# A change to a kernel

A Trainium2 kernel in Tile. Each change is traced through the code before it is run; then its result is given, and at the end why.

## The inputs

From the reference program:

~~~python
D_MODEL = 1024
BATCH = 1
SEQ = 1024
DEPTH = 2
EPS = 1e-6
ROPE_THETA = 10000.0
MASK_VALUE = -1e30
DN_HEADS = 4
DN_DK = 128
DN_DV = 128
DN_CONV = 4
DN_CHUNK = 64
SC_CHANNELS = 512
SC_CONV = 3
HG_HEADS = 4
HG_DK = 128
HG_DV = 128
HG_CHUNK = 64
SWA_PATTERNS = ((128, 1), (512, 4), (2048, 16))
SWA_HEADS = 4
SWA_DH = 128
FFN_HIDDEN = -(-8 * D_MODEL // (3 * 256)) * 256
DN_W = DN_HEADS * DN_DK
DN_VW = DN_HEADS * DN_DV
AB_SPLITS = (2 * DN_W + DN_VW, DN_VW, DN_HEADS, DN_HEADS, SC_CHANNELS, SC_CHANNELS, SC_CHANNELS)
AB_IN = sum(AB_SPLITS)
AB_OUT = DN_VW + SC_CHANNELS
HG_W = HG_HEADS * HG_DK
HG_VW = HG_HEADS * HG_DV
SWA_W = len(SWA_PATTERNS) * SWA_HEADS * SWA_DH
CD_SPLITS = (HG_W, HG_W, HG_VW, HG_VW, SWA_W, SWA_W, SWA_W)
CD_IN = sum(CD_SPLITS)
CD_OUT = HG_VW + SWA_HEADS * SWA_DH
N_EVEN = (DEPTH + 1) // 2
N_ODD = DEPTH // 2
kernel_name = 'hybrid_deltanet_shortconv_hgrn2_dilated_swa'
_drawn_inputs = setup_inputs
def setup_inputs(seed: int = 0) -> dict:
    key = jax.random.key(seed)
    keys = iter(jax.random.split(key, 24))
    f32 = jnp.float32
    def dense(shape, fan_in):
        return jax.random.normal(next(keys), shape, f32) * (fan_in ** -0.5)
    def gain(shape):
        return 1.0 + 0.02 * jax.random.normal(next(keys), shape, f32)
    x = jax.random.normal(next(keys), (BATCH, SEQ, D_MODEL), f32)
    norm_mix_g = gain((DEPTH, D_MODEL))
    norm_ffn_g = gain((DEPTH, D_MODEL))
    norm_final_g = gain((D_MODEL,))
    ab_w_in = dense((N_EVEN, D_MODEL, AB_IN), D_MODEL)
    dn_conv_w = dense((N_EVEN, DN_CONV, 2 * DN_W + DN_VW), DN_CONV)
    dn_a_log = jnp.log(jax.random.uniform(next(keys), (N_EVEN, DN_HEADS), f32, 1.0, 16.0))
    dt = jnp.exp(jax.random.uniform(next(keys), (N_EVEN, DN_HEADS), f32, math.log(1e-3), math.log(1e-1)))
    dn_dt_bias = dt + jnp.log(-jnp.expm1(-dt))
    dn_norm_g = gain((N_EVEN, DN_DV))
    sc_conv_w = dense((N_EVEN, SC_CONV, SC_CHANNELS), SC_CONV)
    ab_w_out = dense((N_EVEN, AB_OUT, D_MODEL), AB_OUT)
    cd_w_in = dense((N_ODD, D_MODEL, CD_IN), D_MODEL)
    hg_lower_bounds = 0.1 * jax.random.normal(next(keys), (N_ODD, HG_W), f32)
    hg_norm_g = gain((N_ODD, HG_DV))
    cd_w_out = dense((N_ODD, CD_OUT, D_MODEL), CD_OUT)
    ffn_w_gate = dense((DEPTH, D_MODEL, FFN_HIDDEN), D_MODEL)
    ffn_w_up = dense((DEPTH, D_MODEL, FFN_HIDDEN), D_MODEL)
    ffn_w_down = dense((DEPTH, FFN_HIDDEN, D_MODEL), FFN_HIDDEN)
    return {'x': x, 'norm_mix_g': norm_mix_g, 'norm_ffn_g': norm_ffn_g, 'norm_final_g': norm_final_g,
            'ab_w_in': ab_w_in, 'dn_conv_w': dn_conv_w, 'dn_a_log': dn_a_log, 'dn_dt_bias': dn_dt_bias,
            'dn_norm_g': dn_norm_g, 'sc_conv_w': sc_conv_w, 'ab_w_out': ab_w_out,
            'cd_w_in': cd_w_in, 'hg_lower_bounds': hg_lower_bounds, 'hg_norm_g': hg_norm_g,
            'cd_w_out': cd_w_out, 'ffn_w_gate': ffn_w_gate, 'ffn_w_up': ffn_w_up, 'ffn_w_down': ffn_w_down}
def setup_inputs(seed=0):
    import zlib
    import numpy as np
    out = dict(_drawn_inputs(seed))
    spreads = {}
    factors = {'norm_ffn_g': 3.262, 'norm_final_g': 2.998, 'dn_norm_g': 7.178, 'hg_norm_g': 8.0}
    for name, (base, spread) in spreads.items():
        noise = np.random.default_rng([zlib.crc32(name.encode()), seed]).standard_normal(out[name].shape)
        drawn = base * np.exp(spread * noise) if base else spread * noise
        out[name] = jnp.asarray(drawn.astype(out[name].dtype))
    for name, factor in factors.items():
        out[name] = (out[name] * factor).astype(out[name].dtype)
    return out
~~~

## The kernel

This version passes the check below. Parts that the changes do not touch are left out, as marked.

~~~python
from contextlib import ExitStack
import numpy as np
import concourse.bass as bass
import concourse.tile as tile
from concourse import mybir
from concourse._compat import with_exitstack
F32 = mybir.dt.float32
F32R = mybir.dt.float32r
I32 = mybir.dt.int32
AF = mybir.ActivationFunctionType
ALU = mybir.AluOpType
PSUM = bass.MemoryType.PSUM
DRAM = bass.MemoryType.DRAM
MULT, ADD, SUB, MAX, MIN = ALU.mult, ALU.add, ALU.subtract, ALU.max, ALU.min
P = 128
T_LEN = 1024
DM = 1024
KT = DM // P
NH = 2
HT = 512
ALL = slice(0, HT)
EPS = 1e-6
# ... lines 23 to 29 left out
R_MIX, R_FFN, R_FIN, R_CONV, R_SC, R_DNG, R_HGG, R_LB, R_ADT, R_END = 0, 16, 32, 40, 88, 100, 101, 102, 106, 114
# ... lines 31 to 41 left out
def hybrid_trunk_kernel(ctx: ExitStack, tc: tile.TileContext, x_t, w_all, w_down, w_ba, vecs, c_f, c_i, c_rope, out):
    nc = tc.nc
    V, S, G, T = nc.vector, nc.scalar, nc.gpsimd, nc.tensor
    dma = nc.sync.dma_start
# ... lines 46 to 76 left out
    def split(hi, lo, src, eng=V):
        S.copy(hi, src)
        eng.tensor_tensor(lo, src, hi.bitcast(F32), op=SUB)
    def unit():
        return ring.tile([P, 2, DM], F32R, tag="w", name="w", bufs=4)
    def wload(*names, ahead=0, halves=False):
        us = []
        for n in names:
            us.append(unit())
            raw = ring.tile([P, DM], F32, tag="raw", name="raw", bufs=2)
            with tc.high_priority(offset=ahead):
                dma(raw, w_all[W_AT[n]])
            for c in (slice(0, HT), slice(HT, DM)) if halves and len(us) == 1 else (slice(0, DM),):
                split(us[-1][:, 0, c], us[-1][:, 1, c], raw[:, c])
# ... lines 91 to 112 left out
    def quarter(pool_=None, name="hn"):
        p, n = (hnp, 8) if pool_ is None else (pool_, 6)
        return tuple(p.tile([P, KH, HT], F32R, tag="hn", name=name + "hl"[z], bufs=n) for z in range(2))
    hd = [[dr.tile([P, KT, HT], F32, name=f"hd{j}{i}") for i in range(NH)] for j in range(3)]
    cat = [[dr.tile([KT, P, HT], F32, name=f"cat{i}{j}") for j in range(NH)] for i in range(2)]
    class Trunk:
# ... lines 119 to 126 left out
        def begin(self, half, src, ds=range(KT)):
            self.h[half] = [self.hp.tile([P, KH, HT], F32, tag=f"h{half}{i}", name=f"h{half}{i}", bufs=1)
                            for i in range(2)]
            self.load(half, src, ds)
        def load(self, half, src, ds):
            for d in ds:
                dma(self.at(half, d), src[:, d, :])
        def at(self, half, d):
            return self.h[half][d // KH][:, d % KH, :]
        def piece(self, half, d, eng=None, cols=ALL, n=None, alone=True):
            n = d if n is None else n
            src = self.at(half, d)[:, cols]
# ... lines 139 to 150 left out
        def sums(self, half, cols=ALL, ahead=0):
# ... lines 152 to 162 left out
            with tc.high_priority(offset=ahead):
                V.tensor_scalar(rows, st[0:n * 32, 0:P], EPS, None, op0=ADD)
# ... lines 165 to 176 left out
        def rms_direct(self, half, cols):
# ... lines 178 to 185 left out
            V.tensor_scalar(v, st[:, 0:n], EPS, None, op0=ADD)
            return self.power(v)
        def spread(self, r):
            n = r.shape[1]
            pb = psm()[:, 0:n * P]
            for j in range(n):
                T.transpose(pb[:, j * P:(j + 1) * P], r[:, j:j + 1].to_broadcast([P, P]), ident)
            return pb
        def save(self, half, d, dst):
            dma(dst[:, d, :], self.at(half, d))
        def scale(self, half, row, pb, ks=range(KT)):
            for k in ks:
                h = self.at(half, k)
                V.scalar_tensor_tensor(h, h, vec[:, row + k:row + k + 1], pb, op0=MULT, op1=MULT)
        def norm(self, half, row, dg=None):
            pb = self.spread(self.rms(half) if dg is None else dg)
            hn = [quarter(), quarter()]
            for k in range(KT):
                self.scale(half, row, pb, (k,))
                split(hk(hn, 0, k), hk(hn, 1, k), self.at(half, k))
            return hn
    def splits(q, src, ks=((0, 2), (2, 4)), eng=V):
        for a, b in ks:
            split(q[0][:, a:b, :], q[1][:, a:b, :], src[:, a:b, :], eng)
    def norm_first(tr, row, dg):
        pb = tr.spread(dg)
        b11, b21 = quarter(), quarter()
        for i, q in enumerate((b11, b21)):
            for k in (0, 2):
                tr.scale(0, row, pb, range(i * KH + k, i * KH + k + 2))
                splits(q, tr.h[0][i], ((k, k + 2),))
        return b11, b21
    class Up:
# ... lines 219 to 230 left out
        def raw(self, kind, f, spare=False):
            t = self.left.tile([P, DM], F32, tag="spare", name="raw", bufs=1) if spare else \
                ring.tile([P, DM], F32, tag="raw", name="raw", bufs=2)
# ... lines 234 to 239 left out
        def part(self, f, src, left, right, later=None, u=None):
            u = u or self.take()
            c = slice(0 if left else HT, DM)
            if later:
                S.copy(u[:, 0, c], src[:, c])
                later(lambda: V.tensor_tensor(u[:, 1, c], src[:, c], u[:, 0, c].bitcast(F32), op=SUB))
            else:
                split(u[:, 0, c], u[:, 1, c], src[:, c])
# ... lines 248 to 253 left out
        def sums(self, a, b):
            s = self.left.tile([P, DM], F32, tag="s", name="ws", bufs=1)
            G.tensor_tensor(s[:, HT:], b[:, :HT], b[:, HT:], op=ADD)
            G.tensor_tensor(s[:, :HT], s[:, HT:], a[:, :HT], op=SUB)
            return s
        def sums_late(self, a, b, s):
            G.tensor_tensor(b[:, :HT], a[:, :HT], b[:, :HT], op=SUB)
            G.tensor_tensor(a[:, HT:], a[:, HT:], s[:, :HT], op=SUB)
# ... lines 262 to 279 left out
        def snap(self, f):
            g = self.g1[f] = self.gate()
            S.copy(g, self.x[f])
# ... lines 283 to 298 left out
        def p6(self, f, t2):
            self.prod(self.x[f], f, "s2", t2, first=False)
            s = self.u2[f] = self.kept(f < 3, "u2")
            S.copy(s, self.x[f])
        def p7(self, f, t3):
            self.prod(self.x[f], f, "s3", t3, first=False)
        def add22(self, f):
            c = self.c22[f] = self.kept(f >= 3, "c22")
            S.copy(c, self.x[f])
# ... lines 308 to 317 left out
        def end12(self, f, b22):
# ... lines 319 to 325 left out
            self.late.append(lambda: dma(self.hid[1, f], h))
            self.tiles[f].append(h)
# ... lines 328 to 337 left out
        def combine(self, f):
            g = f - NF // 2
            if g < 0:
                h0, h1 = self.tiles.pop(f)
                V.tensor_tensor(h0, h1, h0, op=SUB)
# ... lines 343 to 345 left out
            V.tensor_tensor(t2, h1, t2, op=SUB)
            V.tensor_tensor(t3, h1, t3, op=SUB)
            V.tensor_tensor(h0, h0, t2, op=SUB)
# ... lines 349 to 357 left out
        def block_sums(self):
            if self.block:
                c, a = self.block
                V.tensor_tensor(a[:, 3], a[:, 2], a[:, 3], op=ADD)
                V.tensor_tensor(a[:, 2], a[:, 0], a[:, 2], op=SUB)
                V.tensor_tensor(a[:, 0], a[:, 3], a[:, 0], op=SUB)
                V.tensor_tensor(a[:, 1], a[:, 1], a[:, 0], op=SUB)
                dma(self.sums_d.rearrange("s p n -> p s n")[:, :, c], a)
                self.block = None
        def prepared(self, f, src, left, right, u=None):
            todo = []
            self.part(f, src, left, right, todo.append, u)
            return todo[0]
        def run(self, tr, row, b11, b21, hx, close, left, right):
            E = mybir.EngineType
            with tc.manual_schedule(engines={E.PE, E.DVE, E.Activation, E.Pool}):
                b22, t3, t4 = self.turn(tr, row, b11, b21, hx, close, left, right)
# ... lines 375 to 426 left out
        def last_pair(self, b11, b21, b22, t1, t2, t3, t4, hx):
# ... lines 428 to 434 left out
                return ring.tile([P, DM], F32, tag="raw", name="raw", bufs=2)
            def ask(i, raw):
                n = min(2, NF // 2 - 2 * i)
                raws.append((raw.rearrange("p (f t) -> p f t", f=2)[:, 0:n], n))
                dma(raws[-1][0], self.hid[0, 2 * i:2 * i + n].rearrange("f p t -> p f t"))
            def operand(p=None):
                raw, n = raws.pop(0)
                q = (p or hnp).tile([P, KH, HT], F32R, tag="hn", name="hidq", bufs=6 if p else 8)
                split(q[:, 0:n, :], q[:, 2:2 + n, :], raw)
                self.lead.append(q)
            def ask_w(raw):
                i = len(self.lead_w) * DM
                dma(raw, w_down[self.layer][0, 0][:, i:i + DM])
                self.lead_w.append(raw)
            def weight(i):
                u = unit()
                split(u[:, 0, :], u[:, 1, :], self.lead_w[i])
# ... lines 452 to 496 left out
        def turn(self, tr, row, b11, b21, hx, close, left, right):
            def sub(eng, dst, x, y):
                eng.tensor_tensor(dst, x, y, op=SUB)
# ... lines 500 to 505 left out
            u0, g0 = (ring.tile([P, DM], F32, tag="raw", name="raw", bufs=2) for _ in range(2))
# ... lines 507 to 509 left out
            sub(V, sa[:, :HT], sa[:, HT:], ga[:, :HT])
            split(xu[:, 0, :], xu[:, 1, :], sa)
            self.named(1, xu, "s2", "s1")
            self.part_a(0, g0)
            self.part_a(1, ga)
            self.part_a(2, w2)
            s = self.sums(g0, u0)
            sub(G, u0[:, :HT], g0[:, :HT], u0[:, :HT])
# ... lines 518 to 528 stand in the diff
            self.p2(1, b21, psg())
            self.p1(2, b11)
            self.p2(2, b21, psm())
            tr.short.close()
            self.snaps = left("snaps")
            (a0, b0), (a1, b1) = tr.h[0], tr.h[1]
            lo, hi = slice(0, 2), slice(2, 4)
# ... lines 536 to 544 left out
            def high(t, src, cs=(lo, hi)):
                for c in cs:
                    S.copy(t[0][:, c, :], src[:, c, :])
# ... lines 548 to 550 left out
            tr.scale(1, row, pb, (0,))
            g = [self.snap(0)]
            low = self.prepared(0, u0, "s3", "a22")
            s = self.left.tile([P, DM], F32, tag="s", name="ws", bufs=1)
            sub(G, s[:, HT:], ga[:, HT:], sa[:, :HT])
            tr.scale(1, row, pb, (1, 2, 3))
            comb(t1, a0, a1, a0)
            low()
            u1 = self.raw("u", 1)
            tr.scale(1, row, pb, range(KH, KT))
            low = self.prepared(0, g0, None, "s4")
            low()
# ... lines 563 to 567 left out
            g.append(self.snap(1))
# ... lines 569 to 571 left out
            g.append(self.snap(2))
# ... lines 573 to 575 left out
            low = self.prepared(2, sa, "s2", "s1")
# ... lines 577 to 579 left out
            comb(t3, a1, b1, a1, low)
# ... lines 581 to 583 left out
            low = self.prepared(1, u1, "s3", "a22")
            comb(t4, b0, b0, a0, low)
# ... lines 586 to 595 left out
            us.append(self.take())
# ... lines 597 to 602 left out
            low = self.prepared(1, s, None, "s4", us[0])
            low()
            low = self.prepared(2, u2, "s3", "a22", us[1])
            low()
# ... lines 607 to 609 left out
            low = self.prepared(3, a, "a11", "a12")
            self.end(0, t4, b22)
            low()
# ... lines 613 to 617 left out
    class Local(Up):
# ... lines 619 to 638 left out
        def out(self, f, i, half, tile):
            d = self.qk[PAIRS[f]][i, :, half * HT:(half + 1) * HT]
            self.stores.append(lambda: dma(d, tile))
# ... lines 642 to 648 left out
        def silu2(self, f, half, d, x):
            th = self.right.tile([P, HT], F32, tag="sw", name="th", bufs=2)
            S.activation(th, x, AF.Tanh, scale=0.5)
# ... lines 652 to 655 left out
            self.adds.append(add)
        def bounds(self):
            e, s2 = self.lbe[:, 0:4], self.lbe[:, 4:8]
            raw = vec[:, R_LB:R_LB + 4]
            V.tensor_tensor(e, raw, raw, op=SUB)
# ... lines 661 to 663 left out
            V.tensor_tensor(self.lb, e, e, op=SUB)
            V.tensor_scalar(self.omlb, self.lb, -1.0, 1.0, op0=MULT, op1=ADD)
        def decay(self, f, step):
# ... lines 667 to 679 left out
            elif step == 2:
                S.activation(x, x, AF.Exp, scale=-1.0)
            elif step == 3:
                y, c = self.scratch("dy"), self.right.tile([P, HT], F32, tag="c", name="c", bufs=2)
                self.decays[u] += [y, c]
                S.activation(c, x, AF.Ln, scale=self.lb[:, h:h + 1], bias=1.0)
                S.activation(y, x, AF.Ln, scale=1.0, bias=1.0)
            else:
                y, c = self.decays[u][1:]
                if step == 4:
                    V.tensor_tensor(c, c, y, op=SUB)
                elif step == 5:
                    S.activation(y, y, AF.Exp, scale=-1.0)
                elif step == 6:
                    V.scalar_tensor_tensor(x, x, self.omlb[:, h:h + 1], y, op0=MULT, op1=MULT)
                    self.stores.append(lambda: dma(d[3], x))
                else:
                    V.tensor_tensor_scan(y, self.rmask, c, 0.0, op0=MULT, op1=ADD)
                    self.stores.append(lambda: dma(d[2], y))
# ... lines 699 to 701 left out
        def rope(self, f, i, half, src):
# ... lines 703 to 705 left out
            S.copy(sw[0:64], src[64:128])
            S.copy(sw[64:128], src[0:64])
# ... lines 708 to 718 left out
            self.adds.append(add)
        def copy22(self, f):
            c = self.c22[f] = self.right.tile([P, HT], F32, tag="c", name="c", bufs=2)
            S.copy(c, self.x[f])
# ... lines 723 to 771 left out
        def run(self, tr, row, b11, b21, hx, close, left, right):
# ... lines 773 to 775 left out
            with tc.manual_schedule(engines=engines):
                b22, t3, t4 = self.turn(tr, row, b11, b21, hx, close, left, right)
            t1, t2 = self.t12
            with tc.manual_schedule(engines=engines | {E.SP}):
# ... lines 780 to 786 left out
                split(self.lead_w[1][:, 0, :], self.lead_w[1][:, 1, :], self.lead_raw)
                for i, raw in enumerate(self.back):
                    c = slice(2 * i, 2 * i + 2)
                    split(t1[0][:, c, :], t1[1][:, c, :], raw.rearrange("p (k t) -> p k t", k=2))
# ... lines 791 to 797 left out
        def pair(self, f, last, b11, b21, b22, t1, t2, t3, t4):
# ... lines 799 to 807 left out
                        ring.tile([P, DM], F32, tag="raw", name="raw", bufs=2)]
# ... lines 809 to 837 left out
            if last:
                self.lead_w = [unit(), unit()]
                split(self.lead_w[0][:, 0, :], self.lead_w[0][:, 1, :], raws[0])
# ... lines 841 to 846 left out
                self.back = [ring.tile([P, DM], F32, tag="raw", name="raw", bufs=2) for _ in range(2)]
# ... lines 848 to 853 left out
        def early(self, hx):
            def sub(eng, dst, x, y):
                eng.tensor_tensor(dst, x, y, op=SUB)
            xa = hx.tile([P, 2, DM], F32, tag="hn", name="xa", bufs=6)
            xu = hx.tile([P, 2, DM], F32R, tag="hn", name="xu", bufs=6)
            u0, g0 = (ring.tile([P, DM], F32, tag="raw", name="raw", bufs=2) for _ in range(2))
# ... lines 860 to 869 left out
            split(xu[:, 0, :], xu[:, 1, :], sa)
            self.named(1, xu, "s2", "s1")
            low2 = self.prepared(2, w2, "a11", "a12")
            s = self.sums(g0, u0)
            sub(G, u0[:, :HT], g0[:, :HT], u0[:, :HT])
            sub(G, g0[:, HT:], g0[:, HT:], s[:, :HT])
            low = self.prepared(0, s, "s2", "s1")
            self.begun = ga, sa, w2, u0, g0, (low1, low, low2)
        def turn(self, tr, row, b11, b21, hx, close, left, right):
            def sub(eng, dst, x, y):
# ... lines 880 to 891 stand in the diff
            self.p2(1, b21, psg())
            self.p1(2, b11)
            self.p2(2, b21, psm())
            tr.short.close()
            self.snaps = left("snaps")
            (a0, b0), (a1, b1) = tr.h[0], tr.h[1]
            lo, hi = slice(0, 2), slice(2, 4)
            t1, b22 = quarter(name="t1"), quarter(name="b22")
            t2, t3, t4 = quarter(hx, "t2"), quarter(hx, "t3"), quarter(hx, "t4")
# ... lines 901 to 903 left out
                    sub(V, dst[:, c, :], x[:, c, :], y[:, c, :])
                    high(t, dst, (c,))
                    if c is lo:
                        between()
            def high(t, src, cs=(lo, hi)):
                for c in cs:
                    S.copy(t[0][:, c, :], src[:, c, :])
            def rest(t, src):
                for c in (lo, hi):
                    sub(V, t[1][:, c, :], src[:, c, :], t[0][:, c, :].bitcast(F32))
            tr.scale(1, row, pb, (0,))
            g = [self.snap(0)]
# ... lines 916 to 921 stand in the diff
            low()
            u1 = self.raw("u", 1)
            tr.scale(1, row, pb, range(KH, KT))
            low = self.prepared(0, g0, None, "s4")
            low()
            u2 = self.raw("u", 2)
            sub(G, u1[:, :HT], ga[:, :HT], u1[:, :HT])
# ... lines 929 to 931 left out
            g.append(self.snap(1))
# ... lines 933 to 935 left out
            g.append(self.snap(2))
# ... lines 937 to 939 left out
            low = self.prepared(2, sa, "s2", "s1")
# ... lines 941 to 943 left out
            comb(t3, a1, b1, a1, low)
# ... lines 945 to 947 left out
            low = self.prepared(1, u1, "s3", "a22")
            comb(t4, b0, b0, a0, low)
# ... lines 950 to 969 left out
            low = self.prepared(1, s, None, "s4", us)
            low()
# ... lines 972 to 991 left out
    def down(layer, up, tr, hx, hr, src, step, after):
# ... lines 993 to 996 left out
        def weights(src, n):
            w = unit()
            raw = ring.tile([P, DM], F32, tag="raw", name="raw", bufs=2)
            dma(raw[:, 0:n], src)
            split(w[:, 0, 0:n], w[:, 1, 0:n], raw[:, 0:n])
            return w
        def operand(src, i):
# ... lines 1004 to 1008 left out
            split(q[:, 0:n, :], q[:, 2:2 + n, :], raw[:, 0:n])
            return q
        def add(half, d, o, cols=ALL, done=True):
            h = tr.at(half, d)[:, cols]
# ... lines 1013 to 1016 left out
        def last(part, d):
            a, b = slice(0, HT // 2), slice(HT // 2, HT)
            with tc.manual_schedule(engines={mybir.EngineType.PE, mybir.EngineType.DVE}):
# ... lines 1020 to 1027 left out
                pb = tr.spread(r)
                part(ob, range(8, NK), b)
                scaled(1, a, pb, ((0, 2),))
                add(1, d, ob, b)
                scaled(1, a, pb, ((2, 4), (4, 6)))
                r = tr.rms_direct(1, b)
                scaled(1, a, pb, ((6, 8),))
# ... lines 1035 to 1052 left out
        for n, (w_src, _, banks, new, then) in enumerate(products):
            ops[n + 1] = []
            ws = {} if n else dict(enumerate(up.lead_w))
            def at(t):
                if t // 8 not in ws:
                    m = min(DM, ND - t // 8 * DM)
                    ws[t // 8] = weights(w_src[:, t // 8 * DM:t // 8 * DM + m], m)
                return ws[t // 8], slice(t % 8 * P, (t % 8 + 1) * P)
            rms = []
            for q in range(4):
                def part(o, ks, cols=ALL, first=new):
                    for k in ks:
                        w, c = at(q * NK + k)
# ... lines 1066 to 1069 left out
                        if t % 7 == 3 and t < 42 and n + 1 < len(products):
                            ops[n + 1].append(operand(products[n + 1][1], t // 7))
# ... lines 1072 to 1082 left out
                if n < 4 and q % 2 == 0:
                    tr.load(n // 2, src[n // 2], range(n % 2 * KH + q, n % 2 * KH + q + 2))
                then(q)
                if n == len(products) - 1:
                    if q == 0:
                        rms.append(tr.sums(0))
                    if q == 1:
                        step(1)
    def out_proj(name, cat_d, tr, src, order, half, hp, ahead=None):
        qs = {}
        for i, k in enumerate(order):
            if k // KH not in qs:
                qs[k // KH] = quarter()
            tag = ("m", "e4", "m", "e4", "oc", "e4", "t", "attn")[i]
# ... lines 1097 to 1100 left out
            else:
                f = hp.tile([P, 4, P], F32, tag=tag, name="cin", bufs=3 if tag == "e4" else 1)
                f = f.rearrange("p c t -> p (c t)")
            dma(f, cat_d[k])
            if layer and half and i == 7:
                G.tensor_copy(hk(qs, 0, k), f)
                G.tensor_tensor(hk(qs, 1, k), f, hk(qs, 0, k).bitcast(F32), op=SUB)
                continue
            split(hk(qs, 0, k), hk(qs, 1, k), f)
# ... lines 1110 to 1115 left out
        tr.begin(half, src)
        for d0, n in ((0, 4), (4, 2), (6, 2)) if layer and not half else ((0, 2), (2, 2), (4, 2), (6, 2)):
# ... lines 1118 to 1126 left out
            for i, o in enumerate(os_):
# ... lines 1128 to 1130 left out
                h = tr.at(half, d0 + i)
# ... lines 1132 to 1135 left out
    def mixer_ab(hn, rb, hp, tr, first, later, second, close, wba, steps):
# ... lines 1137 to 1140 left out
        scr_d = dr.tile([4, 8, P], F32, name="scr_d")
# ... lines 1142 to 1150 left out
        wqk, wvz = first
# ... lines 1152 to 1160 left out
        def ba_sum(half):
            o = psg()
            for k0 in (0, 4):
                for i in range(4):
                    T.matmul(o[i * 32:(i + 1) * 32, :], wba[:, k0 + i, :], tr.at(half, k0 + i), start=k0 == 0,
# ... lines 1166 to 1190 left out
        terms(1, ka, 0, 1)
        terms(1, ka, 1, 0)
        for ks in (kb[0:2], kb[2:4]):
            for i in range(2):
                terms(i, ks, 0, 0)
                terms(i, ks, 1, 0)
        for i in range(2):
# ... lines 1198 to 1213 stand in the diff
            early[0, which] = lead(o, 0)
        second(0, (2, 3))
        bat = ba_take(0, ob)
        early[0, 3] = proj(wk(wvz, 1), hn[0])
        ba_rows(0, bat)
        second(1)
        early[1, 0] = proj(wk(wqk, 0), hn[1])
# ... lines 1221 to 1228 left out
        with ExitStack() as es:
# ... lines 1230 to 1237 left out
            def scalars():
                with ExitStack() as e2:
# ... lines 1240 to 1245 left out
                    S.activation(t1, t1, AF.Exp, scale=-1.0)
# ... lines 1247 to 1250 left out
                    V.scalar_tensor_tensor(t1, t1, 0.0, t2, op0=MIN, op1=SUB)
# ... lines 1252 to 1266 left out
                    T.matmul(o[:, 0:32], tri, g2, start=True, stop=True)
                    T.matmul(o[:, 32:64], ones, g2, start=True, stop=True)
                    o3 = o[:, 0:64].rearrange("p (a c h) -> p a c h", a=2, c=8)
                    V.tensor_copy(sca["gc"], o3[:, 0])
                    V.tensor_copy(sca["gl"], o3[:, 1])
                    yield
                    o = psm()
# ... lines 1274 to 1281 stand in the diff
                    V.tensor_tensor(t2, sca["gl"], sca["gc"], op=SUB)
                    S.activation(sca["cu"], t2, AF.Exp)
                    S.activation(sca["gt"], sca["gl"], AF.Exp)
            def z_gate(h, half, w, o=None):
                o = o or proj(w, hn[half])
                sz = fil.tile([P, HT], F32, tag="zs", name="zs", bufs=2)
                V.scalar_tensor_tensor(sz, o, 0.5, rb[half], op0=MULT, op1=MULT)
                th = fil.tile([P, HT], F32, tag="zt", name="zt", bufs=2)
# ... lines 1290 to 1292 left out
            def short_conv(tick):
# ... lines 1294 to 1303 left out
                for hh in range(2):
                    wb = wload(("abg", 2 * hh), ("abg", 2 * hh + 1))
                    w = w or wgated(0)
                    for i in range(2):
# ... lines 1308 to 1310 left out
                        for half in range(NH):
                            oc = ticked(wk(w, 0), half)
                            t = fil.tile([P, HT], F32, tag="zt", name="gct", bufs=2)
# ... lines 1314 to 1336 left out
            if True:
                ap_ = ea.enter_context(pool("apool", side="right"))
                def at(tag, shape=(HT,), bufs=2, p=ap_):
                    return p.tile([P] + list(shape), F32, tag=tag, name=tag, bufs=bufs)
                def conv_silu(h, which, w, half, carry, d):
# ... lines 1342 to 1346 left out
                    a = at("cacc", p=fp)
                    row = R_CONV + which * 4 + h
                    for j in range(4):
                        src = xp[:, j:j + HT]
                        wj = vec[:, row + 12 * j:row + 12 * j + 1]
# ... lines 1352 to 1355 left out
                    th = at("cth", p=fp)
                    S.activation(th, a, AF.Tanh, scale=0.5)
                    V.scalar_tensor_tensor(d, th, 1.0, a, op0=ADD, op1=MULT)
                def chunk_mats(h, half, kk, v):
                    c0 = half * 4
                    cx = at("cx", (4, 5 * P), 2)
                    dma(scr_k[c0:c0 + 4, :, h, :].rearrange("c p e -> p c e"),
                        kk[:, 0, :].rearrange("p (c e) -> p c e", c=4))
                    n8 = at("n8", (8,))
                    for i, (src, at0) in enumerate(((kk[:, 0, :], 0), (v, P), (kk[:, 1, :], None))):
# ... lines 1366 to 1368 left out
                        if at0 is not None:
                            S.copy(cx[:, :, at0:at0 + P], o.rearrange("p (c d) -> p c d", c=4))
                        if at0 != P:
                            q2 = at("sqr")
# ... lines 1373 to 1375 left out
                    G.tensor_scalar(n8, n8, 4 * EPS, None, op0=ADD)
                    r8 = at("r8", (8,))
# ... lines 1378 to 1383 left out
                    bc = at("bc", (4, P))
                    dma(bc, scr_d[h:h + 1, c0:c0 + 4, :].to_broadcast([P, 4, P]))
                    dm = at("dm", (4, P))
                    for c in range(4):
                        V.scalar_tensor_tensor(dm[:, c, :], bc[:, c, :], sca["gc"][:, c0 + c, h:h + 1],
                                               turn, op0=SUB, op1=MULT)
                    S.activation(dm, dm, AF.Exp)
                    eg = at("eg", (4, P))
# ... lines 1392 to 1421 left out
                for u in range(8):
                    h, half = divmod(u, 2)
                    if half == 0:
                        wqk, wvz = first if h == 0 else (wload(("ab", h), ("ab", 4 + h)),
                                                         wload(("ab", 8 + h), ("ab", 12 + h)))
                        carry = at("carry", (3, 3), p=fp)
                    kk = at("kq", (2, HT), 3, fp)
                    v = at("vch", p=fp)
# ... lines 1430 to 1433 left out
                    conv_silu(h, 2, wk(wvz, 0), half, carry, v)
                    step(u, 2)
                    z_gate(h, half, wk(wvz, 1), early.pop((u, 3), None))
                    step(u, 3)
                    waiting.append((h, half, kk, v))
            def inverses():
# ... lines 1440 to 1453 left out
                with ExitStack() as e2:
# ... lines 1455 to 1470 left out
                    for j in range(31, 0, -1):
# ... lines 1472 to 1475 left out
                        V.tensor_tensor(y[:, 0:j, j:32], y[:, 0:j, j:32], tv, op=SUB)
# ... lines 1477 to 1483 left out
                    for i in range(2):
                        yts.append(xp_.tile([P, 4, P], F32, name=f"yt{i}"))
                        G.memset(yts[i], 0.0)
                        x64s.append(xp_.tile([64, 4, 64], F32, name=f"x64{i}"))
# ... lines 1488 to 1492 left out
            def delta(yd, xd, load_al, load_cx):
# ... lines 1494 to 1566 left out
                def values(c):
# ... lines 1568 to 1576 left out
                    S.copy(u, v4(pu))
# ... lines 1578 to 1590 left out
                def outputs(c):
# ... lines 1592 to 1603 left out
                    ss = us[c] = bt("ss", [4])
                    V.tensor_reduce(ss, oq, axis=mybir.AxisListType.X, op=ADD)
                def gated(c):
                    half, cc = divmod(c, 4)
                    ss = us[c]
                    rq = sca["rq"][:, c, :]
                    V.tensor_tensor(ss, ss, rq, op=MULT)
                    V.tensor_tensor(ss, ss, rq, op=MULT)
                    V.tensor_scalar(ss, ss, 1.0 / P, EPS, op0=MULT, op1=ADD)
                    rr = bt("rr", [4])
                    G.tensor_tensor(rr, ss, mhalf[:, 0:4], op=ALU.pow)
# ... lines 1615 to 1673 left out
    def mixer_cd(hn, hp, qkd, wv):
# ... lines 1675 to 1679 left out
        with ExitStack() as es:
            def tl(tag, shape=(HT,), bufs=1):
                return wp.tile([P] + list(shape), F32, tag=tag, name=tag, bufs=bufs)
            def hl(tag, shape=(HT,), bufs=1):
                return hp.tile([P] + list(shape), F32, tag=tag, name=tag, bufs=bufs)
# ... lines 1685 to 1697 left out
            attn = hl("attn", (4, P))
            G.memset(attn, 0.0)
            st, carry = hl("st", (3, P)), hl("carry", (P,))
            vts, raws = {}, {}
            def hgrn_v(pair, w, tick, tts=range(8)):
                def put(tt, o):
                    half, j = divmod(tt, 4)
                    if j == 0:
                        while pair and half and done_c[0] < 3:
                            next(hg_chain)
                        vts[pair, half] = hl("vt", (4, 256), 3)
                    S.copy(vts[pair, half][:, j, :], o)
# ... lines 1710 to 1716 left out
            def hgrn_fq(h, half):
                raws[h, half] = [hl(n, bufs=2) for n in ("b", "kk", "q")]
                for i, z in zip((2, 3, 1), raws[h, half]):
                    dma(z, qkd[None, h][i, :, half * HT:(half + 1) * HT])
            def hgrn(h, half, states):
                if half + h == 0:
                    hgrn_fq(0, 0)
                b, kk, q = raws.pop((h, half))
                if h * 2 + half < 7:
                    hgrn_fq(*divmod(h * 2 + half + 1, 2))
                def decayed(bs):
                    n = HT // (2 * bs)
# ... lines 1729 to 1735 stand in the diff
                    if bs > 1:
                        V.tensor_tensor(mb[:, :, 0, :], ref, bb[:, :, 0, :], op=SUB)
                        S.activation(m, m, AF.Exp)
                        V.tensor_tensor(mb[:, :, 0, :], mb[:, :, 0, :], kb[:, :, 0, :], op=MULT)
                    else:
                        S.activation(mb[:, :, 1, :], mb[:, :, 1, :], AF.Exp)
                        G.tensor_copy(mb[:, :, 0, :], kb[:, :, 0, :])
# ... lines 1743 to 1755 left out
                ac = hl("ac", (4, 32))
# ... lines 1757 to 1781 left out
                for r in (0, 64):
                    S.copy(attn[r:r + 32, :, r + 32:r + 64], c4(od[r:r + 32, 2 * P:3 * P]))
                for r in range(2):
                    S.copy(attn[0:64, r::2, 64:128],
# ... lines 1786 to 1790 left out
                t = hl("t")
                S.activation(t, b, AF.Exp)
                V.tensor_tensor(q, q, t, op=MULT)
                ebl = hl("ebl", (4,), 2)
                V.tensor_copy(ebl, c4(t)[:, :, P - 1])
                V.tensor_tensor(b3, b3[:, :, P - 1:P].to_broadcast([P, 4, P]), b3, op=SUB)
# ... lines 1797 to 1799 left out
                kt = hl("e4", (4, P), 3)
# ... lines 1801 to 1803 left out
                S.copy(kt, c4(o))
# ... lines 1805 to 1824 left out
                for c in range(4):
                    T.matmul(po[:, c * P:(c + 1) * P], attn[:, c, :], vt[:, c, hv],
                             start=True, stop=before[c] is None)
                    if before[c] is not None:
                        T.matmul(po[:, c * P:(c + 1) * P], q[:, c * P:(c + 1) * P], before[c],
                                 start=False, stop=True)
                oq = hl("e4", (4, P), 3)
# ... lines 1832 to 1839 stand in the diff
                yield
                yield
                o = psg()
                for c in range(4):
                    T.transpose(o[:, c * P:(c + 1) * P], os_[:, c, :], ident)
                go = hl("e4", (4, P), 3)
                V.tensor_scalar(go, c4(o), vec[:, R_HGG:R_HGG + 1], 0.5, op0=MULT, op1=MULT)
                dma(scr_g[half, h].rearrange("p (c t) -> p c t", c=4), go)
                yield
            def hgrn_gates(tick):
                ws = [wload(("cd", 12 + 2 * i), ("cd", 13 + 2 * i)) for i in range(2)]
                for h in range(4):
                    for half in range(NH):
                        while done_c[0] <= 2 * h + half:
                            next(hg_chain, None)
                        oc = hl("oc")
                        dma(oc, scr_g[half, h])
                        xg = hl("xg", bufs=2)
                        S.activation(xg, halves_of(wk(ws[h // 2], h % 2), half, tick), AF.Tanh, scale=0.5)
# ... lines 1859 to 1861 left out
            def swa_v(p, tick):
# ... lines 1863 to 1868 left out
                def put(tt, o):
                    vs = tl("sw", bufs=2)
                    S.copy(vs, o)
# ... lines 1872 to 1908 left out
            class Attend:
# ... lines 1910 to 1920 left out
                def scores(self, n):
# ... lines 1922 to 1933 left out
                    for j, jj, m, z in self.blocks(n):
# ... lines 1935 to 1937 left out
                        S.activation(s[:, z], s[:, z], AF.Exp, scale=-1.0, bias=nm, accum_out=self.st[:, j, 1:2])
                def short_scores(self):
# ... lines 1940 to 1948 left out
                    for j in range(8):
# ... lines 1950 to 1952 left out
                        S.activation(s[:, z], s[:, z], AF.Exp, scale=-1.0, bias=nm, accum_out=self.st[:, j, 1:2])
                def short_flip(self, n):
# ... lines 1955 to 1957 left out
                    for i in range(2):
                        pt = self.pt[n + i] = diag[i]
                        copy, z = (V.tensor_copy if i else S.copy), o[:, i * P:(i + 1) * P]
                        copy(pt[0:64, 0:256].rearrange("p (a t) -> p a t", t=64)[:, 0::3],
                             z[0:64].rearrange("p (a t) -> p a t", t=64))
                        copy(pt[64:128, 128:192], z[64:128, 0:64])
                        copy(pt[64:128, 64:128], z[64:128, 64:128])
                def flip(self, n):
# ... lines 1966 to 1973 left out
                    (V.tensor_copy if n % 2 else S.copy)(pt[:, 0:z.stop], o[:, 0:z.stop])
# ... lines 1975 to 1981 left out
                def output(self, n):
# ... lines 1983 to 1994 left out
                    S.copy(ol[:, :, 0:P], po.rearrange("p (j d) -> p j d", j=4))
                    w = P + 2
                    sums = self.st[:, 4 * g:4 * g + 4, :]
                    if p == 0:
                        late.append(combine(h, g, ol, sums))
# ... lines 2000 to 2014 left out
            def combine(h, g, ol, sums):
                t, st = [ol], [sums]
                for p in range(2):
# ... lines 2018 to 2020 left out
                    t.append(a)
                    st.append(a[:, :, P:P + 2])
# ... lines 2023 to 2026 left out
                for p in range(3):
                    V.tensor_tensor(w3[:, p, :], st[p][:, :, 0], mx, op=SUB)
                S.activation(w3, w3, AF.Exp, scale=-1.0)
# ... lines 2030 to 2036 left out
                for p in range(1, 3):
                    for j in range(4):
                        x, w = t[p][:, j, 0:P], w3[:, p, j:j + 1]
                        S.activation(x, x, AF.Copy, scale=w)
# ... lines 2041 to 2049 left out
                S.copy(go, o)
                dma(catd[g][4 + h], go)
            done_c, have_v, diag = [0], [0], []
            for i in range(2):
                diag.append(tl(f"dp{i}", (256,)))
# ... lines 2055 to 2064 left out
            def head():
                h, p = wanted.pop(0)
                heads.append([Attend(h, p, *swa_qk(h, p), values(h, p)), 0])
# ... lines 2068 to 2122 left out
    es = ExitStack()
    tr = Trunk(es)
    mes = ExitStack()
    hp = mes.enter_context(pool("mix"))
    HALVES = slice(0, HT), slice(HT, DM)
    w0, w1 = ((unit(), ring.tile([P, DM], F32, tag="raw", name="raw", bufs=2)) for _ in range(2))
    def coming_half(w, name, c):
# ... lines 2130 to 2136 stand in the diff
        x, g = tr.at(half, d), vec[:, R_MIX + d:R_MIX + d + 1]
        hi, lo = hk(hn[half], 0, d), hk(hn[half], 1, d)
        S.activation(hi, x, AF.Copy, scale=g)
        V.scalar_tensor_tensor(lo, x, g, hi.bitcast(F32), op0=MULT, op1=SUB)
    def second(step, ds=None, r=[]):
        if step < 2:
            for d in ds or range(KH * step, KH * step + KH):
# ... lines 2144 to 2146 left out
        elif step == 2:
            r.append(tr.sums(1))
        elif step == 3:
            r.append(tr.inverse(*r.pop()))
        else:
            S.copy(rb[1], tr.spread(r.pop()))
    def coming(name):
        u, raw = unit(), ring.tile([P, DM], F32, tag="raw", name="raw", bufs=2)
        dma(raw, w_all[W_AT[name]])
        return u, raw
    def arrived(u, raw):
        split(u[:, 0, :], u[:, 1, :], raw)
# ... lines 2159 to 2172 left out
    tr.load(0, x_t[0], range(4, KT))
# ... lines 2174 to 2177 left out
    def half_arrived(w, c):
        u, raw = w
        split(u[:, 0, c], u[:, 1, c], raw[:, c])
# ... lines 2181 to 2190 left out
    tr.begin(1, x_t[1])
# ... lines 2192 to 2196 left out
    first[1].append(arrived(*w0))
    V.tensor_tensor(wba[:, :, 0:8], wraw, vec[:, R_MIX:R_MIX + KT, None].to_broadcast([P, KT, 8]), op=MULT)
    squares(0, range(3, KT))
    later = w1
    residual = x_t
    def finish(half, dg):
        pb = tr.spread(dg)
        for k in range(KT):
            tr.scale(half, R_FIN, pb, (k,))
            if k % 2:
                dma(out[half, k - 1:k + 1].rearrange("k p t -> p k t"), tr.h[half][k // KH][:, k % KH - 1:k % KH + 1, :])
    def gain(half, d, cols=ALL):
        h = tr.at(half, d)[:, cols]
        S.activation(h, h, AF.Copy, scale=vec[:, R_FIN + d:R_FIN + d + 1])
    def scaled(half, cols, pb, ks=((0, 2), (2, 4), (4, 6), (6, 8))):
        for a, b in ks:
            h = tr.h[half][a // KH][:, a % KH:a % KH + b - a, cols]
            V.tensor_tensor(h, h, pb[:, None, :].to_broadcast([P, b - a, pb.shape[1]]), op=MULT)
            dma(out[half, a:b, :, cols].rearrange("k p t -> p k t"), h)
    for layer in range(2):
        if layer == 0:
            ahead = [None]
            begun = out_proj("abo", cat[0][0], None, x_t[0], (4, 5, 6, 7, 0, 1, 2, 3), 0, hp, ahead)
            mixer_ab(hn, rb, hp, tr, first, later, second, es.close, wba, begun)
# ... lines 2221 to 2231 left out
        tr = Trunk(es)
        row = R_FFN + layer * KT
        if layer == 0:
            ahead[0] = tr
        for half in range(NH):
            steps = begun if half + layer == 0 else out_proj(("abo", "cdo")[layer], cat[layer][half], tr, residual[half],
                             ((4, 5, 6, 7, 0, 1, 2, 3), (0, 1, 2, 4, 5, 6, 3, 7))[layer], half, hp)
            for d, _ in enumerate(steps):
# ... lines 2240 to 2243 left out
                if half == 1 and d == 3:
                    b1 = norm_first(tr, row, dg)
        mes.close()
        hes = ExitStack()
        with ExitStack() as fes:
            hx = hes.enter_context(pool("hx"))
            up = Up(layer, fes.enter_context(pool("sums")))
            up.run(tr, row, *b1, hx, es.close, lambda n: fes.enter_context(pool(n)),
# ... lines 2252 to 2254 left out
        with ExitStack() as fes:
            tr = Trunk(es)
            hr = fes.enter_context(pool("hr"))
            for half in range(NH):
                tr.begin(half, None, ())
# ... lines 2260 to 2266 left out
            def step(q, sums=None):
                if q == 0:
                    nxt.append(tr.inverse(*sums))
                if q == 1:
                    if layer == 0:
                        nxt.append(tr.norm(0, R_MIX + KT, nxt.pop()))
# ... lines 2273 to 2301 left out
def laid_out(i):
# ... lines 2303 to 2316 left out
    x_t = np.ascontiguousarray(i["x"][0].reshape(NH, HT, KT, P).transpose(0, 3, 2, 1))
# ... lines 2318 to 2323 left out
    return [x_t, w_all, w_down, w_ba, np.ascontiguousarray(vecs)] + shape_constants()
def kernel(**inputs):
# ... lines 2326 to 2330 left out
    for i, a in enumerate(laid_out({k: np.asarray(v) for k, v in inputs.items()})):
        arrays[f"in_{i}_dram"] = a
        args.append(nc.dram_tensor(f"in_{i}_dram", a.shape, mybir.dt.from_np(a.dtype), kind="ExternalInput").ap())
    args.append(nc.dram_tensor("out_0_dram", (NH, KT, P, HT), F32, kind="ExternalOutput").ap())
# ... lines 2335 to 2339 left out
~~~

## The check

Each version is built for the chip and then run in the instruction-level simulator with its race detector on. The run must end, and the outputs must be finite and agree with the reference within bounds. A version can fail by a data race, a semaphore race, a deadlock, NaN or inf, wrong values, a read of memory that it has not written, or a refusal by the build. The simulator fills memory that was never written with NaN and refuses most reads of bytes that still belong to an earlier tile. Tile gives a tile its slot at its first write; tiles of one tag take their slots in the order in which the code first writes them, while other ready work may be reordered; a deadlock over slots is found when the kernel is built.

## Change 1, to the kernel above

~~~diff
--- before.py
+++ after.py
@@ -518,11 +518,11 @@
             sub(G, g0[:, HT:], g0[:, HT:], s[:, :HT])
             low = self.prepared(0, s, "s2", "s1")
             self.p1(0, b11)
+            low()
             parts = tr.sums(1)
             y = self.y[0] = psg()
             self.prod(y, 0, "a12", b21, last=False, ks=(0,))
             dg = tr.inverse(*parts)
-            low()
             self.prod(y, 0, "a12", b21, first=False, ks=(1, 2, 3))
             pb = tr.spread(dg)
             self.p1(1, b11)
@@ -880,12 +880,12 @@
                 eng.tensor_tensor(dst, x, y, op=SUB)
             ga, sa, w2, u0, g0, lows = self.begun
             self.p1(0, b11)
+            lows[0]()
             parts = tr.sums(1)
             y = self.y[0] = psg()
             self.prod(y, 0, "a12", b21, last=False, ks=(0,))
             dg = tr.inverse(*parts)
-            for low in lows:
-                low()
+            lows[1]()
             self.prod(y, 0, "a12", b21, first=False, ks=(1, 2, 3))
             pb = tr.spread(dg)
             self.p1(1, b11)
@@ -916,6 +916,7 @@
             low = self.prepared(0, u0, "s3", "a22")
             s = self.left.tile([P, DM], F32, tag="s", name="ws", bufs=1)
             sub(G, s[:, HT:], ga[:, HT:], sa[:, :HT])
+            lows[2]()
             tr.scale(1, row, pb, (1, 2, 3))
             dma(self.b12, a1)
             comb(t1, a0, a1, a0)
@@ -1198,16 +1199,15 @@
             terms(i, kb, 0, 1, last=True)
         ob = ba_sum(0)
         os3.append(proj(wk(wvz, 0), hn[0], (0, 1), last=False))
+        u, raw = later
+        split(u[:, 0, :], u[:, 1, :], raw)
+        wvz.append(u)
         parts = tr.sums(0)
         proj(wk(wvz, 0), hn[0], (2,), os3[2], first=False, last=False)
         r = tr.inverse(*parts)
-        u, raw = later
-        S.copy(u[:, 0, :], raw)
-        wvz.append(u)
         proj(wk(wvz, 0), hn[0], (3, 4, 5), os3[2], first=False, last=False)
         pb = tr.spread(r)
         proj(wk(wvz, 0), hn[0], (6, 7), os3[2], first=False)
-        V.tensor_tensor(u[:, 1, :], raw, u[:, 0, :].bitcast(F32), op=SUB)
         second(0, (0, 1))
         S.copy(rb[0], pb)
         for which, o in enumerate(os3):
@@ -1274,8 +1274,7 @@
                     T.transpose(o[:32, 0:P], sca["gc"].rearrange("p c h -> p (c h)"), ident)
                     gct = fp.tile([P, HT], F32, tag="bat", name="gct", bufs=1)[0:32, 0:P]
                     V.tensor_copy(gct, o[:32, 0:P])
-                    for h in range(4):
-                        dma(scr_d[h], gct[h:32:4])
+                    dma(scr_d.rearrange("h c t -> c h t"), gct)
                     S.activation(t1, sca["gc"], AF.Exp)
                     V.tensor_scalar(sca["c2"], t1, -2.0, None, op0=MULT)
                     V.tensor_scalar(sca["c1"], sca["beta"], 0.5, None, op0=MULT)
@@ -1729,7 +1728,7 @@
                     def v4(ap):
                         return ap.rearrange("p (n a j) -> p n a j", a=2, j=bs)
                     bb, kb, qb = v4(b), v4(kk), v4(q)
-                    m = hl("m", bufs=3) if bs < 64 else hl("e4", (4, P), 3).rearrange("p c t -> p (c t)")
+                    m = hl("t") if bs == 8 else hl("m", bufs=3) if bs < 64 else hl("e4", (4, P), 3).rearrange("p c t -> p (c t)")
                     mb = v4(m)
                     ref = bb[:, :, 0, bs - 1:bs].to_broadcast([P, n, bs])
                     V.tensor_tensor(mb[:, :, 1, :], bb[:, :, 1, :], ref, op=SUB)
@@ -1832,8 +1831,8 @@
                 S.activation(oq, c4(po), AF.Square)
                 ss = hl("ss", (4,), 2)
                 V.tensor_reduce(ss, oq, axis=mybir.AxisListType.X, op=ADD)
-                V.tensor_scalar(ss, ss, 1.0 / P, 4 * EPS, op0=MULT, op1=ADD)
                 rr = hl("rr", (4,), 2)
+                G.tensor_scalar(ss, ss, 1.0 / P, 4 * EPS, op0=MULT, op1=ADD)
                 G.tensor_tensor(rr, ss, mhalf[:, 0:4], op=ALU.pow)
                 os_ = hl("e4", (4, P), 3)
                 V.tensor_tensor(os_, c4(po), rr[:, :, None].to_broadcast([P, 4, P]), op=MULT)
@@ -2130,7 +2129,10 @@
         dma(w[1][:, c], w_all[W_AT[name]][:, c])
     coming_half(w0, ("ab", 0), HALVES[0])
     dma(vec, vecs)
-    tr.begin(0, x_t[0], range(4))
+    tr.begin(0, x_t[0], ())
+    for d in range(2):
+        S.dma_start(tr.at(0, d), x_t[0][:, d, :])
+    tr.load(0, x_t[0], (2, 3))
     hn = [[quarter(), quarter()] for _ in range(NH)]
     rb = [hp.tile([P, HT], F32, name=f"rb{half}") for half in range(NH)]
     def scaled_in(half, d):
~~~

### Trace

1. Hunks in diff order.
- `Up.turn`: `low()` for block 0's `s2`/`s1` unit moves ahead of `tr.sums(1)`; a V subtract into `u[:, 1, c]`, ring tag `w`.
- `Local.turn`, top: the loop over three `lows` becomes `lows[0]()` before `tr.sums(1)` and `lows[1]()` after `tr.inverse`.
- `Local.turn`, later: `lows[2]()` now stands after `sub(G, s[:, HT:], ...)`.
- `mixer_ab`: the unit from `later` is split in one call before `tr.sums(0)`; tags `w` and `raw`.
- `scalars`: four DMAs into `scr_d[h]` become one over a rearranged view; `gct` is [32, 128].
- `decayed`: for `bs == 8` the tile has tag `t` (one slot) instead of `m`.
- `hgrn`: the scale-and-add on `ss` moves from V to G, and `rr` is created a line earlier.
- Start: pieces 0 and 1 of `x_t[0]` are loaded from the Activation queue, 2 and 3 from SP.

2. `Up.turn`. Could V now stand in front of work that its own input needs? `low` reads `s`, written by G in `self.sums(g0, u0)`, and the high half, written by `S.copy(u[:, 0, c], src[:, c])` inside `prepared`. Both are issued earlier, and `s` was needed by that copy anyway. The unit's slot is claimed at the S copy, not at the V write. The `w` tag has four slots, and this stretch makes `part_a(0)`, `part_a(1)`, `part_a(2)` and this unit, while `xu` lies in `hx`. That is four units, so the copy needs none of this stretch's products to finish. V does not wait on the later `a12` product. No cycle appears.

3. `Local`: which closure is which? `early` ends with `self.begun = ga, sa, w2, u0, g0, (low1, low, low2)`. Thus `lows[1]` is `prepared(0, s, "s2", "s1")`, and `lows[2]` is `low2 = self.prepared(2, w2, "a11", "a12")`. The creation of `low1` is left out. Its call only moved earlier, so its readers cannot lose their writer by this edit. `lows[1]` keeps its place, before `prod(y, ..., ks=(1, 2, 3))`.

4. What does `low2` still owe? `prepared` calls `self.part(f, src, left, right, todo.append, u)`. With `later` set, `part` runs only `S.copy(u[:, 0, c], src[:, c])` and hands the rest to the closure: `V.tensor_tensor(u[:, 1, c], src[:, c], u[:, 0, c].bitcast(F32), op=SUB)`. With both names given, `left` is truthy, so `c = slice(0, 1024)`. The unit is `[P, 2, DM]` float32r, 8192 bytes per partition. After `early`, bytes 0 to 4095 are written and bytes 4096 to 8191 are not. They hold whatever the slot's former tile left, or the initial NaN.

5. Who reads block 2's unit, and when? The new program order of `Local.turn` is: `self.p1(0, b11)`, `lows[0]()`, `tr.sums(1)`, first part of `a12` for block 0, `tr.inverse`, `lows[1]()`, rest of that product, `tr.spread`, `self.p1(1, b11)`, `self.p2(1, b21, psg())`, `self.p1(2, b11)`, `self.p2(2, b21, psm())`. Then come `tr.short.close()`, the quarters, `tr.scale(1, row, pb, (0,))`, `self.snap(0)`, `prepared(0, u0, "s3", "a22")`, the G subtract and at last `lows[2]()`.
For block 0 the printed product against `b21` is on `"a12"`, following `p1(0, b11)`. For block 2 the same pair is `p1(2, b11)` and `p2(2, b21)`, and the unit bearing `a11` and `a12` of block 2 is the one from step 4.

6. Could those two calls do without `u[:, 1, :]`? The bodies of `p1`, `p2` and `prod` are left out, so the exact matmul list cannot be quoted. The printed lines still bound it. The low half exists only as the second piece of a split operand: `Up.turn` prepares the same unit through `self.part_a(2, w2)` before the products, and the old `Local.turn` ran all three closures before `self.p1(1, b11)`. The unit carries only `a11` and `a12`. Later block 2 calls prepare other units: `prepared(2, sa, "s2", "s1")` has its own. A low half first written after both `a11` and `a12` products would have no reader.

7. Could the dependency tracker repair the order? It records a read against writes already issued. When `p1(2, b11)` is traced, no write to `u[:, 1, :]` of this tile exists; only the S copy to `u[:, 0, :]` does. The subtract, traced later, gets an edge the other way: it must follow the PE reads. `manual_schedule` covers PE and V in this stretch, and its printed use gives no means to reverse a traced edge. So on every schedule PE loads the low weights before V writes them. The slot is assigned, by the S copy, but these 4096 bytes still belong to an earlier tile of tag `w`. This is a read of stale or unwritten bytes, not a race, because the later write is ordered after the read.

8. Does the late closure also cause a deadlock? `prepared(0, u0, ...)` takes a further `w` unit before `lows[2]()`. Its slot can come from block 0's `a11`/`a12` unit, whose last readers lie far back. Nothing in that chain waits for `lows[2]`.

9. `mixer_ab`. Is `u` appended before use? `wvz.append(u)` follows the split, and `wk(wvz, 1)` comes well after in `early[0, 3] = proj(wk(wvz, 1), hn[0])`. The V subtract reads `raw` and the high half, both earlier. Closed.

10. `scr_d`. Does row order hold? `sca["gc"]` is transposed as `"p c h -> p (c h)"`, so row r = 4c + h: row 0 is (0, 0), row 13 is (3, 1), row 31 is (7, 3). The view `"h c t -> c h t"` walks c, then h, then t, giving [8, 4, 128] against [32, 128]; both have 4096 elements in the same order. The old `gct[h:32:4]` gave the same mapping. The multi-dimension side is in DRAM and the SBUF side steps partitions in dim 0 only, as the Trainium skill's "DMA: Bandwidth & Descriptors" requires. Whether the builder accepts unequal ranks is not shown by these lines; some doubt for a refusal stays.

11. `decayed` with tag `t`. The later `t = hl("t")` is first written by `S.activation(t, b, AF.Exp)`, after the copies into `attn`. The previous half's `t` was last read by `V.tensor_copy(ebl, ...)` or the `q` multiply, as far as printed. The lines between are partly left out, yet the block products feed `attn` before `t`, so one slot alternates without a visible cycle.

12. `ss` on G: SBUF operand, fp32, four columns, written by the V reduce and read by the G power on the same partitions. The Trainium skill's "GPSIMD Engine Reference" warns of stale reads only across cores' partitions; here each core reads its own. The start-up DMAs: `begin(..., ())` creates both tiles, pieces 0, 1 come by S, 2, 3 by SP, and 4 to 7 by the later `tr.load`. The destinations are disjoint and complete.

13. Weighing: the `lows[2]` move is met on every schedule, in layer 1's feed-in to `turn`. The one rival is a build objection to the `scr_d` shapes, which is only possible. The forecast is that the simulator will refuse PE's read of the low half of block 2's `a11`/`a12` unit.

Verdict before the run: it reads memory that it has not written, or goes out of bounds (chance of passing: 4 in 100).

### Result

The version read memory that it had not written, or went out of bounds.

~~~text
RuntimeError: Attempt to read data for sbuf tensor w_9287 (id: 1075) accessed memory that's potentially conflicting with
  - w_9192 (line 81, id: 1062)
~~~

## Trying a fix

Steps 4 to 7 and 13 found this. Reader w_9287 (id 1075) is likely block 2's `a11`/`a12` unit; its unwritten low half still belongs to w_9192 (id 1062, line 81). Only `lows[2]()` is misplaced: it must precede `self.p1(2, b11)`, so it goes directly after `lows[1]()`.

~~~diff
--- before.py
+++ after.py
@@ -887,4 +887,5 @@
             dg = tr.inverse(*parts)
             lows[1]()
+            lows[2]()
             self.prod(y, 0, "a12", b21, first=False, ks=(1, 2, 3))
             pb = tr.spread(dg)
@@ -917,5 +918,4 @@
             s = self.left.tile([P, DM], F32, tag="s", name="ws", bufs=1)
             sub(G, s[:, HT:], ga[:, HT:], sa[:, :HT])
-            lows[2]()
             tr.scale(1, row, pb, (1, 2, 3))
             dma(self.b12, a1)
~~~

The V subtract that fills block 2's low half is again traced before both of its products, in the place where the passing version had it, while `lows[0]()` stays ahead of `tr.sums(1)`. No tile or slot is added. The failing version got through the build, so its slots and `scr_d` shapes were accepted. A later fault in `decayed`, `ss` or the outputs could still have been hidden; the printed lines show none. Chance of passing: 91 in 100.

The patched version passed the check.

The run confirms that the late `lows[2]()` was the fault; the patched version was not run on a chip. In the message, w_9287 is the tile that is read, not the reader; neither the reading instruction nor the half is named. The patch cures it with no added order: block 2's subtract is back where the old loop had it. Given up is the change's delay of that subtract past `sub(G, s[:, HT:], ...)`. The other hunks passed together; none was tested alone. That the unit's readers are `p1(2, b11)` and `p2(2, b21, psm())` rests on left-out bodies.

## Why change 1 failed

The rule is write before read in program order: a read is ordered only after writes already traced. That is how Tile orders accesses; the message reports only the refused read. Before the change, the loop over `lows` issued all three low-half writes ahead of `self.p1(1, b11)`. A chip would be harmed: PE would multiply by the old unit's low half, and the later subtract is ordered after that read (not run).

The trace in hindsight. The forecast was right; steps 4, 5 and 7 decided it. Unproved: step 2, "That is four units". `Up.turn` prints `named(1, xu, ...)` and three `part_a` calls plus `prepared(0, s, "s2", "s1")`: four takes if `xu` lies in `hx`, as in `early`, and each `part_a` takes one, but the creation of `xu` in `Up.turn` and `part_a`'s body are left out, so the count is unproved and not shown wrong. Step 7 says that `manual_schedule` covers PE and V, but the engine set of `Local.run` is left out. Step 6 rested on the unseen `p1`, `p2` and `prod`; step 8 and step 11 rested partly on left-out lines. The patched version keeps the `scr_d` DMA, so step 10's doubt over unequal ranks is settled: the build accepts it. It also settles step 11 for slots, and the G `ss` change for the simulator only. It does not have the late call, so step 8 is settled by the failing version itself: that version was built and reached the simulator, and a slot deadlock would have been found at the build.

To carry over. When a deferred closure that writes part of a tile is moved later, find the first instruction in program order that reads those bytes, and check that the call still stands before it.
